# A change to a kernel

A Trainium2 kernel in raw Bass. Each change is traced through the code before it is run; then its result is given, and at the end why.

## The inputs

From the reference program:

~~~python
D_MODEL = 1024
BATCH = 1
SEQ = 512
DEPTH = 1
C_CONV = 512
CONV_WIDTH = 31
RW_HEADS = 8
RW_HEAD_DIM = 64
RW_WIDTH = RW_HEADS * RW_HEAD_DIM
LORA_W = 32
LORA_A = 32
LORA_G = 96
N_BRANCH = 2
PK_HEADS = 8
PK_DIM = 256
PK_HALF = PK_DIM // 2
N_KEYS = 128
N_EXPERTS = N_KEYS * N_KEYS
PK_TOPK = 16
EXPERT_BLOCK = 128
NORM_EPS = 1e-6
LN_EPS = 1e-5
GN_EPS = 64e-5
COL_CONV = 2 * C_CONV
COL_RKV = 3 * RW_WIDTH
COL_LORA = LORA_W + LORA_A + LORA_G
COL_GATE = N_BRANCH * D_MODEL
D_IN = COL_CONV + COL_RKV + COL_LORA + COL_GATE
kernel_name = 'hybrid_conv_rwkv7_peer_block'
_drawn_inputs = setup_inputs
def setup_inputs(seed: int = 0) -> dict:
    key = jax.random.key(seed)
    ks = jax.random.split(key, 40)
    f32 = jnp.float32
    L = DEPTH
    def nrm(k, shape, std):
        return jax.random.normal(k, shape, f32) * std
    def ones_noise(k, shape, base=1.0):
        return base + 0.05 * jax.random.normal(k, shape, f32)
    return {
        'x': jax.random.normal(ks[0], (BATCH, SEQ, D_MODEL), f32),
        'norm_mix_g': ones_noise(ks[1], (L, D_MODEL)),
        'w_in': nrm(ks[2], (L, D_MODEL, D_IN), D_MODEL ** -0.5),
        'conv_dw': nrm(ks[3], (L, CONV_WIDTH, C_CONV), CONV_WIDTH ** -0.5),
        'conv_dw_b': nrm(ks[4], (L, C_CONV), 0.02),
        'conv_ln_g': ones_noise(ks[5], (L, C_CONV)),
        'conv_ln_b': nrm(ks[6], (L, C_CONV), 0.02),
        'conv_pw': nrm(ks[7], (L, C_CONV, D_MODEL), C_CONV ** -0.5),
        'conv_pw_b': nrm(ks[8], (L, D_MODEL), 0.02),
        'rw_mu': jax.random.uniform(ks[9], (L, COL_RKV + COL_LORA), f32),
        'rw_w0': jax.random.uniform(ks[10], (L, RW_WIDTH), f32, -5.0, -1.0),
        'rw_w2': nrm(ks[11], (L, LORA_W, RW_WIDTH), 0.3 * LORA_W ** -0.5),
        'rw_a0': nrm(ks[12], (L, RW_WIDTH), 0.1),
        'rw_a2': nrm(ks[13], (L, LORA_A, RW_WIDTH), LORA_A ** -0.5),
        'rw_g2': nrm(ks[14], (L, LORA_G, RW_WIDTH), LORA_G ** -0.5),
        'rw_k_k': ones_noise(ks[15], (L, RW_WIDTH), 0.85),
        'rw_k_a': ones_noise(ks[16], (L, RW_WIDTH)),
        'rw_r_k': nrm(ks[17], (L, RW_HEADS, RW_HEAD_DIM), 0.1),
        'rw_gn_g': ones_noise(ks[18], (L, RW_WIDTH)),
        'rw_gn_b': nrm(ks[19], (L, RW_WIDTH), 0.02),
        'rw_w_o': nrm(ks[20], (L, RW_WIDTH, D_MODEL), RW_WIDTH ** -0.5),
        'w_out': nrm(ks[21], (L, D_MODEL, D_MODEL), D_MODEL ** -0.5),
        'norm_ffn_g': ones_noise(ks[22], (L, D_MODEL)),
        'peer_wq': nrm(ks[23], (L, D_MODEL, PK_HEADS * PK_DIM), D_MODEL ** -0.5),
        'peer_keys': nrm(ks[24], (L, PK_HEADS, 2, N_KEYS, PK_HALF), PK_HALF ** -0.5),
        'peer_u': nrm(ks[25], (L, N_EXPERTS, D_MODEL), D_MODEL ** -0.5),
        'peer_v': nrm(ks[26], (L, N_EXPERTS, D_MODEL), 0.25),
        'norm_f_g': ones_noise(ks[27], (D_MODEL,)),
    }
def setup_inputs(seed=0):
    import zlib
    import numpy as np
    out = dict(_drawn_inputs(seed))
    spreads = {}
    factors = {'conv_dw_b': 3.136,
     'conv_ln_b': 4.842,
     'conv_pw_b': 3.677,
     'rw_w2': 5.589,
     'rw_a0': 3.529,
     'rw_k_k': 12.095,
     'rw_gn_g': 3.119,
     'rw_gn_b': 15.329,
     'conv_ln_g': 3.101,
     'norm_ffn_g': 3.207}
    for name, (base, spread) in spreads.items():
        noise = np.random.default_rng([zlib.crc32(name.encode()), seed]).standard_normal(out[name].shape)
        drawn = base * np.exp(spread * noise) if base else spread * noise
        out[name] = __import__('jax').numpy.asarray(drawn.astype(out[name].dtype))
    for name, factor in factors.items():
        out[name] = (out[name] * factor).astype(out[name].dtype)
    return out
~~~

## The kernel

This version passes the check below. Parts that the changes do not touch are left out, as marked.

~~~python
from contextlib import ExitStack
import numpy as np
import concourse.bass as bass
from concourse import mybir
F32 = mybir.dt.float32
F32R = mybir.dt.float32r
U32 = mybir.dt.uint32
ALU = mybir.AluOpType
ACT = mybir.ActivationFunctionType
AX = mybir.AxisListType
P = 128
D, T = 1024, 512
DC = D // P
CB = 512 // P
TAPS = 31
HEADS, HD = 8, 64
CHUNK = 64
TT = T // P
LW, LA, LG = 32, 32, 96
PKH, TOPK, NK = 8, 16, 128
NORM_EPS, LN_EPS, GN_EPS = 1e-6, 1e-5, 64e-5
C_ID, C_M1024, C_M512, C_HEAD1, C_HEADM, C_STRICT, C_INCL, C_E1, C_E1T, C_E2, C_E4, C_E8, C_E16, C_E32, \
    C_IOTA = range(15)
NCONST = 15
VEC = [("gmix", DC), ("dw", CB * TAPS), ("dwb", CB), ("lng", CB), ("lnb", CB), ("pwb", DC), ("mu", 12),
       ("mua", 1), ("mub", 1), ("w0", CB), ("a0", CB), ("kk", CB), ("ka", CB), ("rk", CB), ("gng", CB),
       ("gnb", CB), ("gffn", DC), ("gf", DC), ("eps", 3)]
VOFF = {}
# ... lines 29 to 32 left out
NVEC = _o
W_RKV, W_CONV, W_MIX, W_OUT, W_Q = 0, 12, 20, 44, 52
NW = 68
WRAW, WSPL = 4, 2
MIX_ORDER = [("a", 0), ("b", 0), ("a", 1), ("b", 1)]
for _d in range(DC):
    MIX_ORDER += [("p", _d)] + ([("a", _d + 2), ("b", _d + 2)] if _d + 2 < DC else [])
G = 4
PRE = 2
NG = NK // G
T_W = 32
NTB = T // T_W
NPRE = PRE * NG
KB = 1024
def build(nc, xT, consts, reset, vecs, wlora, wall, w2a2, g2, keysT, uT, v_tab, w_dram, g_dram, yT):
    def at(name, kb, shape, dt=F32):
        return nc.alloc_sbuf_tensor_at(name, shape, dt, offset=16512 + int(kb * KB))
# ... lines 50 to 59 left out
    lgs = at("lgs", 70, [LG, T])
    glu = at("glu", 72, [P, CB, TAPS - 1 + T])
    cy = at("cy", 81, [P, CB, T])
    w2a2_s = at("w2a2_s", 89, [LW + LA, 512])
    g2_s = at("g2_s", 91, [LG, 512])
# ... lines 65 to 74 left out
    rs = at("rs", 179, [P, T])
# ... lines 76 to 109 left out
    yt = r_in
    bonus = k_in
    cyH = at("cyH", 125, [P, CB, T], F32R)
    cyL = at("cyL", 133, [P, CB, T], F32R)
    oH = at("oH", 157, [P, CB, T], F32R)
# ... lines 115 to 117 left out
    sga = at("sga", 60, [P, 2, T])
    sgw = at("sgw", 64, [P, 2, T])
    ma = at("ma", 68, [P, T])
    mb = at("mb", 72, [P, T])
    mm_ = at("mm_", 74, [P, T])
    xr = at("xr", 76, [P, 2, T])
    gsq = at("gsq", 189, [P, T])
    h2H = at("h2H", 93, [P, DC, T], F32R)
    h2L = at("h2L", 109, [P, DC, T], F32R)
    qt = at("qt", 44, [P, 2, T])
    keys = at("keys", 48, [P, 2 * PKH, NK])
    tv = at("tv", 56, [P, TT, 2, PKH, TOPK])
    ti = at("ti", 60, [P, TT, 2, PKH, TOPK], U32)
# ... lines 131 to 164 left out
    def C(i):
        return cst[:, i, :]
    def vc(name, i=0, n=1, rows=P):
        o = VOFF[name] + i
        return vec[0:rows, o:o + n]
    def bc1(a, n):
        return a.unsqueeze(2).broadcast_to([P, a.shape[1], n, a.shape[2]])
    def bc2(a, n):
        return a.unsqueeze(3).broadcast_to([P, a.shape[1], a.shape[2], n])
    def bc(col, n):
        return col.unsqueeze(2).broadcast_to([P, col.shape[1], n])
    with ExitStack() as ctx:
        def sem(name):
            return ctx.enter_context(nc.semaphore(name))
        bank = [ctx.enter_context(nc.psum_tensor(f"bank{i}", [P, 512], F32)) for i in range(8)]
        filled = [sem(f"bank{i}_filled") for i in range(8)]
# ... lines 181 to 190 left out
        h_new, h_high, h_split = sem("h_new"), sem("h_high"), sem("h_split")
        sq_ready, sq_used = sem("sq_ready"), sem("sq_used")
        zero_ready = sem("zero_ready")
        shift_ready, rkv_ready = sem("shift_ready"), sem("rkv_ready")
        lora_shifted, lora_ready = sem("lora_shifted"), sem("lora_ready")
        conv_out, conv_last, cy_sq = sem("conv_out"), sem("conv_last"), sem("cy_sq")
        cy_norm, cy_sig, cy_ready = sem("cy_norm"), sem("cy_sig"), sem("cy_ready")
        kn_root = sem("kn_root")
        dec_sig, cum_ready, exps_ready, kn_ready, sqk_ready = (sem(n) for n in [
            "dec_sig", "cum_ready", "exps_ready", "kn_ready", "sqk_ready"])
        a_sig, rk_ready, feats_ready, state_ready, sdec_ready = (sem(n) for n in [
            "a_sig", "rk_ready", "feats_ready", "state_ready", "sdec_ready"])
        hl_again, ysq_ready, o_ready, h_again = (sem(n) for n in ["hl_again", "ysq_ready", "o_ready", "h_again"])
# ... lines 204 to 213 left out
        uh_ready, ul_ready, scores_done, gelu_ready = (sem(n) for n in [
            "uh_ready", "ul_ready", "scores_done", "gelu_ready"])
        act_ready, ah_ready, al_ready = sem("act_ready"), sem("ah_ready"), sem("al_ready")
        vh_ready, vl_ready, unit_done, sweep_done, acc_added = (sem(n) for n in [
            "vh_ready", "vl_ready", "unit_done", "sweep_done", "acc_added"])
        y_ready, y_stored = sem("y_ready"), [sem(f"y{i}_stored") for i in range(2)]
        block = ctx.enter_context(nc.Block())
        def wait_filled(eng, name):
            eng.wait_ge(filled[turn[name][0]], turn[name][1])
        def wait_taken(eng, name):
            eng.wait_ge(taken[turn[name][0]], turn[name][2])
        def fill_sem(name):
            return filled[turn[name][0]]
        def take_sem(name):
            return taken[turn[name][0]]
        def ps(name):
            return bank[turn[name][0]]
        @block.tensor
        def _(pe):
            def begin(name, b):
                if takes[b]:
                    pe.wait_ge(taken[b], takes[b])
                fills[b] += 1
                takes[b] += 1
                turn[name] = (b, fills[b], takes[b])
                return bank[b]
            def mm(out, lhsT, rhs, start=True, stop=True):
                return pe.matmul(out, lhsT, rhs, start=start, stop=stop, skip_group_check=True)
            def mm3(out, lH, lL, rH, rL, first, last):
                mm(out, lH, rH, first, False)
                mm(out, lH, rL, False, False)
                return mm(out, lL, rH, False, last)
            def project(name, b, n, xH, xL, splits=None):
                o = begin(name, b)
                pe.wait_ge(wl_ready, n + 1)
                for c in range(DC):
                    if splits is not None:
                        pe.wait_ge(h_split, splits + c + 1)
                    last = mm3(o[:, :], wH[:, n % WSPL, c, :], wL[:, n % WSPL, c, :], xH[:, c, :], xL[:, c, :],
                               c == 0, c == DC - 1)
                last.then_inc(fill_sem(name), 1)
            def mean_square(name, b, sqt, nth):
                o = begin(name, b)
                fills[b] -= 1
                for c in range(DC):
                    pe.wait_ge(sq_ready, nth * DC + c + 1)
                    mm(o[:, :], C(C_M1024), sqt[:, c % 2, :], c == 0, c == DC - 1).then_inc(sq_used, 1)
            pe.wait_ge(s_cst, 48)
            mean_square("ms1", 0, sq, 0)
# ... lines 263 to 266 left out
                    pe.wait_ge(h_split, c + 1)
                    last = mm3(o[0:n, :], wloH[:, c, lo:lo + n], wloL[:, c, lo:lo + n], hH[:, c, :], hL[:, c, :],
                               c == 0, c == DC - 1)
                last.then_inc(fill_sem(name), 1)
            for n in range(W_MIX):
                project(f"w{n}", (3, 1)[n % 2], n, hH, hL)
            def conv_stats():
                o = begin("cmean", 2)
                for i in range(CB):
                    if i < CB - 1:
                        pe.wait_ge(conv_out, i + 1)
                    else:
                        pe.wait_ge(conv_last, 1)
                    last = mm(o[:, :], C(C_M512), cy[:, i, :], i == 0, i == CB - 1)
                last.then_inc(filled[2], 1)
                pe.wait_ge(hl_again, DC)
                mix_block(0)
                mix_block(1)
                o = begin("cvar", 2)
                for i in range(CB):
                    pe.wait_ge(cy_sq, i + 1)
                    last = mm(o[:, :], C(C_M512), glu[:, i, 0:T], i == 0, i == CB - 1)
                last.then_inc(filled[2], 1)
            pe.wait_ge(lora_ready, 2)
            pe.wait_ge(s_small, 32)
            ring = [0]
            def tile_bank():
                ring[0] += 1
                return ring[0] % 5
            def low_rank(t):
                ts_ = slice(t * P, (t + 1) * P)
                for name, r0, r1 in (("zw", 0, LW), ("za", LW, LW + LA)):
                    o = begin(f"{name}{t}", tile_bank())
                    for i in range(CB):
                        last = mm(o[:, i * P:(i + 1) * P], w2a2_s[r0:r1, i * P:(i + 1) * P], lwa[r0:r1, ts_])
                    last.then_inc(fill_sem(f"{name}{t}"), 1)
            def head_sum(name, s, t):
                o = begin(f"{name}{t}", tile_bank())
                pe.wait_ge(s, t + 1)
                mm(o[:, :], C(C_HEAD1), sqh[:, :, :].rearrange("p a b -> p (a b)")).then_inc(
                    fill_sem(f"{name}{t}"), 1)
            def token_major(t):
                pe.wait_ge(feats_ready, t + 1)
                for name, src in (("nkt", nkt[:, t % 2]), ("v", v_in[:, :, t * P:(t + 1) * P]),
                                  ("be", be[:, t % 2]), ("ke", ke[:, t % 2])):
                    o = begin(f"{name}T{t}", tile_bank())
                    for i in range(CB):
                        last = pe.transpose(o[:, i * P:(i + 1) * P], src[:, i, :], C(C_ID))
                    last.then_inc(fill_sem(f"{name}T{t}"), 1)
            def products(t):
                pe.wait_ge(feats_ready, t + 1)
                f = {"n": nkt, "b": bh, "k": kh, "r": rt}
                for name, l, r in (("M", "n", "b"), ("MT", "b", "n"), ("ak", "k", "n"), ("rb", "b", "r"),
                                   ("rq", "k", "r")):
                    for par in range(2):
                        rows = slice(HD * par, HD * par + HD)
                        o = begin(f"{name}{par}_{t}", tile_bank())
                        for i in range(CB):
                            last = mm(o[:, i * P:(i + 1) * P], f[l][rows, t % 2, i, :], f[r][rows, t % 2, i, :])
                        last.then_inc(fill_sem(f"{name}{par}_{t}"), 1)
            def invert(t):
                for lv in range(5):
                    for par in range(2):
                        o = begin(f"X{lv}{par}_{t}", tile_bank())
                        wait_taken(pe, f"MT{par}_{t}")
                        wait_taken(pe, f"M{par}_{t}" if lv == 0 else f"N{lv - 1}{par}_{t}")
                        for i in range(4):
                            last = mm(o[:, i * P:(i + 1) * P], lt[:, par, i, :], nn[:, par, i, :])
# ... lines 335 to 410 left out
            for t in range(TT):
# ... lines 412 to 423 left out
                if more:
                    token_major(t + 1)
            def mix_block(k):
                kind, d = MIX_ORDER[k]
                n = W_MIX + k
                if kind != "p":
                    project(f"g{kind}{d}", 3 if kind == "a" else 4, n, hH, hL)
                    return
                pe.wait_ge(wl_ready, n + 1)
                for name, b, c0, xH, xL in ((f"pw{d}", 5, 0, cyH, cyL), (f"wo{d}", 6, CB, oH, oL)):
                    o = begin(name, b)
                    for c in range(CB):
                        last = mm3(o[:, :], wH[:, n % WSPL, c0 + c, :], wL[:, n % WSPL, c0 + c, :],
                                   xH[:, c, :], xL[:, c, :], c == 0, c == CB - 1)
                    last.then_inc(fill_sem(name), 1)
            conv_stats()
            wait_taken(pe, f"Y{2 * TT - 1}")
            for i in range(CB):
                o = begin(f"gmean{i}", 0)
                mm(o[:, :], C(C_HEADM), yt[:, i, :]).then_inc(filled[0], 1)
                if i in (1, 3):
                    mix_block(2 + i // 2)
                o = begin(f"gvar{i}", 1)
                pe.wait_ge(ysq_ready, i + 1)
                mm(o[:, :], C(C_HEADM), gsq[:, :]).then_inc(filled[1], 1)
                o = begin(f"gate{i}", 2)
                mm(o[:, :], g2_s[:, i * P:(i + 1) * P], lgs[:, :]).then_inc(filled[2], 1)
            pe.wait_ge(o_ready, CB)
            pe.wait_ge(cy_ready, CB)
            for k in range(4, len(MIX_ORDER)):
                mix_block(k)
            pe.wait_ge(mix_ready, 2 * DC)
            for d in range(DC):
                project(f"wout{d}", 3 + d % 2, W_OUT + d, mixH, mixL)
            mean_square("ms2", 7, sq2, 1)
            def key_scores(m):
                o = begin(f"sc{m}", 1 + m % 2)
                wait_taken(pe, f"q{m}")
                pe.wait_ge(s_keys, 16)
                for t in range(TT):
                    last = mm(o[:, t * P:(t + 1) * P], qt[:, m % 2, t * P:(t + 1) * P], keys[:, m, :])
                last.then_inc(fill_sem(f"sc{m}"), 1)
# ... lines 466 to 470 left out
            def scores(n, s, quarter=None):
                if not quarter:
                    pe.wait_ge(ul_ready, n + 1)
                    pe.wait_ge(gelu_ready, n + 1)
                for c in range(DC) if quarter is None else (2 * quarter, 2 * quarter + 1):
                    last = mm3(bank[4 + s][:, :], uH[:, s, c, :], uL[:, s, c, :], h2H[:, c, :], h2L[:, c, :],
                               c == 0, c == DC - 1)
                if c == DC - 1:
                    last.then_inc(scores_done, 1)
# ... lines 480 to 519 left out
            def group(q, par, more):
                for sweep in range(2):
                    for g in range(G):
                        unit(q, par, G * sweep + g)
                    if more:
                        scores(NPRE + 2 * (q + 1) + sweep, sweep)
# ... lines 526 to 549 left out
            def load_u(row, slot):
                src = uT[row] if isinstance(row, int) else uT[bass.ds(row, 1)].rearrange("o p c n -> p (o c) n")
                sp.dma_start(uraw[:, slot, :, :], src).then_inc(u_loaded[slot], 16)
            def pre_row(i, j):
                return 2 * G * i + G * (j // 2) + j % 2
            def load_v(q, u):
                g, half = u % G, u // G
                sp.dma_start(vraw[:, half, g, :], v_tab[bass.ds((G * q + g) * P, P), half * 512:(half + 1) * 512]
                             ).then_inc(v_loaded[u], 16)
            def load_wg(q, par):
                sp.dma_start(wg[:, par], w_dram[:, :, bass.ds(q * G, G), :].rearrange("b p e t -> p b e t")
                             ).then_inc(wg_loaded[par], 16)
                sp.dma_start(gl[:, par], g_dram[bass.ds(q * PRE, PRE)].rearrange("n p t -> p n t")
                             ).then_inc(wg_loaded[par], 16)
            def store_g(n, s):
                sp.wait_ge(gelu_ready, n + 3)
                dst = g_dram[n] if isinstance(n, int) else g_dram[bass.ds(n, 1)].rearrange("n p t -> p (n t)")
                sp.dma_start(dst, ge[:, s, :]).then_inc(g_stored[s], 16)
# ... lines 568 to 578 left out
            def beside_w(i, last):
                for j in range(4):
                    n = NPRE // 2 + 4 * i + j
                    sp.wait_ge(ul_ready, n + 1)
                    load_u(G * (j // 2) + PRE + j % 2 if last else pre_row(NPRE // 8 + i + 1, j), j)
                    if j % 2:
                        sp.wait_ge(wst_ready, 2 + 16 * i + 8 * (j // 2) + 8)
                        b = j // 2
                        sp.dma_start(w_dram[bass.ds(2 * i + b, 1)].rearrange("b p e t -> p (b e) t"),
                                     wst[:, b, :, :]).then_inc(wst_stored[b], 16)
                    store_g(n, j % 2)
# ... lines 590 to 597 left out
            def group_loads(q, par, more):
                for s in range(2):
                    if more:
                        sp.wait_ge(ul_ready, NPRE + 2 * q + s + 1)
                        load_u(G * (q + 2) + PRE + s, 2 * par + s)
                    for u in range(4 * s, 4 * s + 4):
                        sp.wait_ge(vl_ready, 2 * G * q + u + 1)
                        load_v(q + 1, u)
                    if s == 0 and more:
                        sp.wait_ge(act_ready, G * q + G)
                        load_wg(q + 2, par)
# ... lines 609 to 618 left out
        def _(act):
            def fn(out, in_, f, **kw):
                return act.activation(out, in_, f, **kw)
            def root(out, name, k):
                return fn(out, ps(name)[:, :], ACT.Sqrt, bias=vc("eps", k))
            def wjob(n):
                if n < W_MIX:
                    return f"w{n}"
                if n < W_OUT:
                    kind, d = MIX_ORDER[n - W_MIX]
                    return {"a": "ga", "b": "gb", "p": "wo"}[kind] + str(d)
                return f"wout{n - W_OUT}" if n < W_Q else f"q{n - W_Q}"
            def split_h(n):
                if n >= NW:
                    return
                act.wait_ge(w_loaded[n % WRAW], 16 * (n // WRAW + 1))
                if n >= WSPL:
                    wait_filled(act, wjob(n - WSPL))
                fn(wH[:, n % WSPL, :, :], wraw[:, n % WRAW, :, :], ACT.Copy).then_inc(wh_ready, 1)
# ... lines 638 to 680 left out
            def conv_squares():
                for i in range(CB):
                    if i < CB - 1:
                        act.wait_ge(cy_norm, i + 1)
                    else:
                        wait_taken(act, "cmean")
                    fn(glu[:, i, 0:T], cy[:, i, :], ACT.Square).then_inc(cy_sq, 1)
            def decay_and_a(t):
                for name, dst, col in (("zw", ld, "w0"), ("za", aa, "a0")):
                    wait_filled(act, f"{name}{t}")
                    if t:
                        act.wait_ge(feats_ready, t)
                    for i in range(CB):
                        last = fn(dst[:, i, :], ps(f"{name}{t}")[:, i * P:(i + 1) * P], ACT.Sigmoid,
                                  bias=vc(col, i))
                    last.then_inc(take_sem(f"{name}{t}"), 1)
            def kk_squares(t):
                act.wait_ge(kn_ready, t + 1)
                if t:
                    wait_filled(act, f"rk{t - 1}")
                fn(sqh[:, :, :], kn[:, :, :], ACT.Square).then_inc(sqk_ready, 1)
            def root_and_exps(t):
                wait_taken(act, f"kn{t}")
                fn(be[:, t % 2], be[:, t % 2], ACT.Sqrt).then_inc(kn_root, 1)
                act.wait_ge(cum_ready, t + 1)
                fn(em[:, :, :], bb[:, :, :], ACT.Exp, scale=-1.0)
                fn(ep[:, :, :], bb[:, :, :], ACT.Exp)
                fn(ex[:, :, :], ex[:, :, :], ACT.Exp).then_inc(exps_ready, 1)
            def token_copies(t):
                for name, dst in (("nkt", nkt_tok), ("v", v_tok), ("be", be_tok), ("ke", ke_tok)):
                    wait_filled(act, f"{name}T{t}")
                    if t >= 2:
                        wait_filled(act, f"Y{2 * t - 3}")
                    fn(dst[:, t % 2, :], ps(f"{name}T{t}")[:, :], ACT.Copy).then_inc(take_sem(f"{name}T{t}"), 1)
            def chunk_copies(c):
                rows = slice(CHUNK * (c % 2), CHUNK * (c % 2) + CHUNK)
                wait_filled(act, f"SA{c}")
                if c:
                    wait_filled(act, f"Y{c - 1}")
                fn(sa[rows, :], ps(f"SA{c}")[rows, :], ACT.Copy).then_inc(take_sem(f"SA{c}"), 1)
                wait_filled(act, f"Y{c}")
                fn(yt[:, :, c * CHUNK:(c + 1) * CHUNK],
                   ps(f"Y{c}")[:, 0:CB * CHUNK].rearrange("p (a b) -> p a b", b=CHUNK), ACT.Copy).then_inc(
                       take_sem(f"Y{c}"), 1)
            decay_and_a(0)
# ... lines 726 to 728 left out
            for t in range(TT):
# ... lines 730 to 733 left out
                if t:
                    wait_filled(act, f"Y{2 * t - 1}")
                fn(w1t[:, :, :], ps(f"W1{t}")[:, :].rearrange("p (a b) -> p a b", b=P), ACT.Copy).then_inc(
                    take_sem(f"W1{t}"), 1)
                wait_filled(act, f"MV{t}")
                fn(mv[:, :], ps(f"MV{t}")[:, :], ACT.Copy).then_inc(take_sem(f"MV{t}"), 1)
                if more:
                    kk_squares(t + 1)
# ... lines 742 to 746 left out
                    token_copies(t + 1)
            split_h(W_MIX)
            split_h(W_MIX + 1)
            for c in range(DC):
                fn(hH[:, c, :], h[:, c, :], ACT.Copy).then_inc(h_again, 1)
            conv_squares()
            def gate(k):
                kind, d = MIX_ORDER[k]
                name = f"g{kind}{d}"
                wait_filled(act, name)
                if d >= 2:
                    act.wait_ge(mix_ready, 2 * (d - 1))
                fn((sga if kind == "a" else sgw)[:, d % 2, :], ps(name)[:, :], ACT.Sigmoid).then_inc(
                    take_sem(name), 1)
                split_h(W_MIX + k + 2)
            gate(0)
            gate(1)
            wait_filled(act, "cvar")
            root(rs[:, :], "cvar", 1).then_inc(take_sem("cvar"), 1)
            for i in range(CB):
                wait_taken(act, f"gmean{i}")
                fn(gsq[:, :], yt[:, i, :], ACT.Square).then_inc(ysq_ready, 1)
                if i in (1, 3):
                    gate(2 + i // 2)
                wait_filled(act, f"gvar{i}")
                if i:
                    wait_taken(act, f"gate{i - 1}")
                root(ma[:, :], f"gvar{i}", 2).then_inc(take_sem(f"gvar{i}"), 1)
            for i in range(CB):
                act.wait_ge(cy_norm, CB - 1 + i + 1)
                fn(glu[:, i, 0:T], cy[:, i, :], ACT.Sigmoid).then_inc(cy_sig, 1)
            for k in range(4, len(MIX_ORDER)):
                if MIX_ORDER[k][0] == "p":
                    wait_filled(act, f"wo{MIX_ORDER[k][1]}")
                    split_h(W_MIX + k + 2)
                else:
                    gate(k)
            for d in range(DC):
                wait_filled(act, f"wout{d}")
                split_h(W_OUT + d + 2)
            for c in range(DC):
                wait_taken(act, f"wout{c}")
                if c >= 2:
                    act.wait_ge(sq_used, DC + c - 1)
                fn(sq2[:, c % 2, :], x1[:, c, :], ACT.Square).then_inc(sq_ready, 1)
            act.wait_ge(sq_used, 2 * DC)
            root(rs2[:, :], "ms2", 0).then_inc(take_sem("ms2"), 1)
            for c in range(DC):
                act.wait_ge(h_new, DC + c + 1)
                fn(h2H[:, c, :], h2f[:, c % 2, :], ACT.Copy).then_inc(h_high, 1)
            for m in range(2 * PKH):
                wait_filled(act, f"q{m}")
                if m >= 2:
                    wait_filled(act, f"sc{m - 2}")
                fn(qt[:, m % 2, :], ps(f"q{m}")[:, :], ACT.Copy).then_inc(take_sem(f"q{m}"), 1)
                split_h(W_Q + m + 2)
            def u_high(n, lap, slot):
                act.wait_ge(u_loaded[slot], 16 * lap + 16)
                if not (isinstance(n, int) and n < 2):
                    act.wait_ge(scores_done, n - 1)
                fn(uH[:, slot % 2, :, :], uraw[:, slot, :, :], ACT.Copy).then_inc(uh_ready, 1)
            def gelu(n, s):
                act.wait_ge(scores_done, n + 1)
                fn(ge[:, s, :], bank[4 + s][:, :], ACT.Gelu).then_inc(gelu_ready, 1)
            def ahead(n0, i, j):
                u_high(n0 + 4 * i + j + 1, n0 // 4 + i + (j + 1) // 4, (j + 1) % 4)
# ... lines 813 to 828 left out
            for t in range(TT):
                for j, name in enumerate(("e1", "e2", "gt")):
                    wait_filled(act, f"{name}T{t}")
                    fn(et[:, j, t * P:(t + 1) * P], ps(f"{name}T{t}")[:, 0:P], ACT.Copy).then_inc(
                        take_sem(f"{name}T{t}"), 1)
            act.sem_inc(wst_ready, 2)
            def w_batches(i, j):
                for b in range(4):
                    act.wait_ge(wmm_done, 4 + 16 * i + 4 * j + b + 1)
                    o = 4 * (4 * (j % 2) + b)
                    fn(wst[:, j // 2, :, o:o + 4].rearrange("p e t -> p t e"),
                       bank[6 + b % 2][:, :].rearrange("p (t e) -> p t e", t=4), ACT.Copy).then_inc(wst_ready, 1)
            def beside_w(i, first):
                for j in range(4):
                    if not first and j % 2 == 0:
                        act.wait_ge(wst_stored[j // 2], 16 * i)
                    w_batches(i, j)
                    ahead(NPRE // 2, i, j + 1)
                    act.wait_ge(g_stored[j % 2], 16 * (NPRE // 4 + 2 * i + j // 2))
                    gelu(NPRE // 2 + 4 * i + j, j % 2)
# ... lines 849 to 852 left out
            def a_high(q, par, g):
                act.wait_ge(act_ready, G * q + g + 1)
                fn(aH[:, par * G + g, :], af[:, g % 2, :], ACT.Copy).then_inc(ah_ready, 1)
            def v_high(q, u):
                act.wait_ge(v_loaded[u], 16 * q + 16)
                if not (isinstance(q, int) and q == 0 and u < 4):
                    prev_q, pu = (q, u - 4) if u >= 4 else (q - 1, u + 4)
                    if pu % G == G - 1:
                        act.wait_ge(sweep_done, 8 * prev_q + 4 * (pu // G) + 4)
                    else:
                        act.wait_ge(unit_done, 6 * prev_q + 3 * (pu // G) + pu % G + 1)
                fn(vH[:, u % 4, :], vraw[:, u // G, u % G, :], ACT.Copy).then_inc(vh_ready, 1)
            def own_gelu(q, s):
                if isinstance(q, int) and q == 0:
                    act.wait_ge(g_stored[s], 16 * NPRE // 2)
                else:
                    act.wait_ge(act_ready, G * (q - 1) + PRE + s + 1)
                gelu(NPRE + 2 * q + s, s)
# ... lines 871 to 905 left out
        def _(dve):
            count = [0]
            def tick(ins):
                count[0] += 1
                ins.then_inc(dve_order, 1)
            def after():
                dve.wait_ge(dve_order, count[0])
            tt, tsc, stt = dve.tensor_tensor, dve.tensor_scalar, dve.scalar_tensor_tensor
            def split_l(n):
                if n >= NW:
                    return
                dve.wait_ge(wh_ready, n + 1)
                tt(wL[:, n % WSPL, :, :], wraw[:, n % WRAW, :, :], wH[:, n % WSPL, :, :], ALU.subtract).then_inc(
                    wl_ready, 1)
# ... lines 920 to 988 left out
            def flat(a):
                return a.rearrange("p a b -> p (a b)")
            def masked(name, dst, mask, par):
                wait_filled(dve, name)
                m = C(mask).unsqueeze(1).broadcast_to([P, 4, P])
                tt(dst, ps(name)[:, :].rearrange("p (a b) -> p a b", b=P), m, ALU.mult).then_inc(take_sem(name), 1)
# ... lines 995 to 1045 left out
            def masks_and_inverse(t):
# ... lines 1047 to 1067 left out
                for lv in range(5):
# ... lines 1069 to 1071 left out
                    for par in range(2):
                        for name, dst in ((f"N{lv}{par}_{t}", nn[:, par]), (f"NT{lv}{par}_{t}", nt[:, s, par])):
# ... lines 1074 to 1076 left out
                            wait_filled(dve, f"NT{lv}{par}_{t}")
                            tt(dst, ps(name)[:, :].rearrange("p (a b) -> p a b", b=P), dst, ALU.add).then_inc(
                                take_sem(name), 1)
            def new_state(c):
# ... lines 1081 to 1090 left out
                for par in range(2):
                    rows = slice(HD * par, HD * par + HD)
                    ins = tt(state[rows, :, rows],
                             ps(f"ST{c}")[rows, :].rearrange("p (a b) -> p a b", b=P)[:, :, rows],
                             sdec[rows, :, rows], ALU.add)
                ins.then_inc(take_sem(f"ST{c}"), 1)
            decays(0)
            keys_and_rates(0)
# ... lines 1099 to 1111 left out
            split_l(W_MIX + 1)
            dve.wait_ge(conv_out, CB - 1)
            dve.wait_ge(conv_last, 1)
            wait_filled(dve, "cmean")
            for i in range(CB):
                tt(cy[:, i, :], cy[:, i, :], ps("cmean")[:, :], ALU.subtract).then_inc(
                    cy_norm if i < CB - 1 else take_sem("cmean"), 1)
            wait_taken(dve, "cmean")
            split_l(W_MIX + 2)
            split_l(W_MIX + 3)
            wait_taken(dve, "cvar")
            tick(dve.reciprocal(rs[:, :], rs[:, :]))
            after()
            for i in range(CB):
                tick(tt(cy[:, i, :], cy[:, i, :], rs[:, :], ALU.mult))
                after()
                tsc(cy[:, i, :], cy[:, i, :], vc("lng", i), vc("lnb", i), ALU.mult, ALU.add).then_inc(cy_norm, 1)
            for i in range(CB):
                wait_filled(dve, f"gmean{i}")
                tt(yt[:, i, :], yt[:, i, :], ps(f"gmean{i}")[:, :], ALU.subtract).then_inc(take_sem(f"gmean{i}"), 1)
                if i in (1, 3):
                    split_l(W_MIX + 4 + i // 2)
                wait_taken(dve, f"gvar{i}")
                tick(dve.reciprocal(ma[:, :], ma[:, :]))
                after()
                tick(tt(yt[:, i, :], yt[:, i, :], ma[:, :], ALU.mult))
                after()
                tick(tsc(yt[:, i, :], yt[:, i, :], vc("gng", i), vc("gnb", i), ALU.mult, ALU.add))
                after()
                tick(tt(yt[:, i, :], yt[:, i, :], bonus[:, i, :], ALU.add))
                after()
                wait_filled(dve, f"gate{i}")
                tt(yt[:, i, :], yt[:, i, :], ps(f"gate{i}")[:, :], ALU.mult).then_inc(take_sem(f"gate{i}"), 1)
                wait_taken(dve, f"gate{i}")
                tick(dve.tensor_copy(oH[:, i, :], yt[:, i, :]))
                after()
                tt(oL[:, i, :], yt[:, i, :], oH[:, i, :], ALU.subtract).then_inc(o_ready, 1)
            for i in range(CB):
                dve.wait_ge(cy_sig, i + 1)
                tick(tt(cy[:, i, :], cy[:, i, :], glu[:, i, 0:T], ALU.mult))
                after()
                tick(dve.tensor_copy(cyH[:, i, :], cy[:, i, :]))
                after()
                tt(cyL[:, i, :], cy[:, i, :], cyH[:, i, :], ALU.subtract).then_inc(cy_ready, 1)
            dve.wait_ge(o_ready, CB)
            for k in range(4, len(MIX_ORDER)):
                kind, d = MIX_ORDER[k]
                if kind != "p":
                    split_l(W_MIX + k + 2)
                    continue
                wait_taken(dve, f"ga{d}")
                wait_filled(dve, f"pw{d}")
                stt(ma[:, :], ps(f"pw{d}")[:, :], vc("pwb", d), sga[:, d % 2, :], ALU.add, ALU.mult).then_inc(
                    take_sem(f"pw{d}"), 1)
                wait_taken(dve, f"gb{d}")
                wait_filled(dve, f"wo{d}")
                tt(mb[:, :], ps(f"wo{d}")[:, :], sgw[:, d % 2, :], ALU.mult).then_inc(take_sem(f"wo{d}"), 1)
                wait_taken(dve, f"pw{d}")
                wait_taken(dve, f"wo{d}")
# ... lines 1171 to 1173 left out
                dve.wait_ge(mix_ready, 2 * d + 1)
                tt(mixL[:, d, :], mm_[:, :], mixH[:, d, :], ALU.subtract).then_inc(mix_ready, 1)
                dve.wait_ge(mix_ready, 2 * d + 2)
                split_l(W_MIX + k + 2)
            for d in range(DC):
                dve.wait_ge(xr_loaded, 16)
                wait_filled(dve, f"wout{d}")
                tt(x1[:, d, :], ps(f"wout{d}")[:, :], x1[:, d, :], ALU.add).then_inc(take_sem(f"wout{d}"), 1)
                split_l(W_OUT + d + 2)
            wait_taken(dve, "ms2")
            tick(dve.reciprocal(rs2[:, :], rs2[:, :]))
            after()
            for c in range(DC + 1):
# ... lines 1187 to 1190 left out
                if c:
                    dve.wait_ge(h_high, DC + c)
                    tt(h2L[:, c - 1, :], h2f[:, (c - 1) % 2, :], h2H[:, c - 1, :], ALU.subtract).then_inc(h_split, 1)
            for m in range(2 * PKH):
                split_l(W_Q + m + 2)
                hd, half = m // 2, m % 2
                wait_filled(dve, f"sc{m}")
                S = [ps(f"sc{m}")[:, t * P:(t + 1) * P] for t in range(TT)]
# ... lines 1199 to 1203 left out
                for t in range(TT):
                    tick(dve.max_index(ti[:, t, half, hd, 0:8], v8[t], S[t]))
                    ins = dve.match_replace(scr[:, t, :], v8[t], S[t], -3.0e38)
                    if t < TT - 1:
                        tick(ins)
                ins.then_inc(take_sem(f"sc{m}"), 1)
                wait_taken(dve, f"sc{m}")
                for t in range(TT):
# ... lines 1212 to 1262 left out
            def u_low(n, slot):
                dve.wait_ge(uh_ready, n + 1)
                tt(uL[:, slot % 2, :, :], uraw[:, slot, :, :], uH[:, slot % 2, :, :], ALU.subtract).then_inc(
                    ul_ready, 1)
# ... lines 1267 to 1278 left out
            def weigh(q, lap, par, g):
                if g == 0:
                    dve.wait_ge(wg_loaded[par], 32 * lap + 32)
                if g >= PRE:
                    dve.wait_ge(gelu_ready, NPRE + 2 * q + g - PRE + 3)
                if not (isinstance(q, int) and q == 0 and g < 2):
                    dve.wait_ge(al_ready, G * q + g - 1)
                src = gl[:, par, g, :] if g < PRE else ge[:, g - PRE, :]
                tt(af[:, g % 2, :].rearrange("p (b t) -> p b t", t=T_W), src.rearrange("p (b t) -> p b t", t=T_W),
                   wg[:, par, :, g, :], ALU.mult).then_inc(act_ready, 1)
            def a_low(q, par, g):
                dve.wait_ge(ah_ready, G * q + g + 1)
                tt(aL[:, par * G + g, :], af[:, g % 2, :], aH[:, par * G + g, :], ALU.subtract).then_inc(al_ready, 1)
            def v_low(q, u):
                dve.wait_ge(vh_ready, 2 * G * q + u + 1)
                tt(vL[:, u % 4, :], vraw[:, u // G, u % G, :], vH[:, u % 4, :], ALU.subtract).then_inc(vl_ready, 1)
            def add_up(q, sweep):
                for j in range(4):
                    dve.wait_ge(sweep_done, 8 * q + 4 * sweep + j + 1)
                    dst = x1[:, 4 * sweep + j, :]
                    tt(dst, bank[j][:, :], dst, ALU.add).then_inc(acc_added, 1)
# ... lines 1300 to 1348 left out
        def _(pool):
            pool.wait_ge(s_cst, 48)
            pool.wait_ge(zero_ready, 1)
            steps = 0
            for i in range(CB - 1):
                wait_taken(pool, f"w{W_CONV + 2 * i + 1}")
                for j in range(TAPS):
                    dst = cy[:, i, :] if j == 0 else tapped[:, j % 2, :]
                    pool.tensor_scalar(dst, glu[:, i, j:j + T], vc("dw", i * TAPS + j), vc("dwb", i) if j == 0 else None,
                                       ALU.mult, *([ALU.add] if j == 0 else [])).then_inc(pool_order, 1)
                    steps += 1
                    if j:
                        pool.wait_ge(pool_order, steps)
                        ins = pool.tensor_tensor(cy[:, i, :], cy[:, i, :], tapped[:, j % 2, :], ALU.add)
                        ins.then_inc(pool_order if j < TAPS - 1 else conv_out, 1)
                        steps += j < TAPS - 1
            for c in range(DC):
                pool.wait_ge(h_again, c + 1)
                pool.tensor_tensor(hL[:, c, :], h[:, c, :], hH[:, c, :], ALU.subtract).then_inc(hl_again, 1)
            pool.wait_ge(hl_again, DC)
            wait_taken(pool, f"ST{2 * TT - 1}")
            pool.wait_ge(conv_out, CB - 1)
            pool.dma_start(x1[:, :, :], xT).then_inc(xr_loaded, 16)
            wait_taken(pool, f"wout{DC - 1}")
            pool.dma_start(keys[:, :, :], keysT).then_inc(s_keys, 16)
            def u_low(n, slot):
                pool.wait_ge(uh_ready, n + 1)
                pool.tensor_tensor(uL[:, slot % 2, :, :], uraw[:, slot, :, :], uH[:, slot % 2, :, :],
                                   ALU.subtract).then_inc(ul_ready, 1)
            u_low(0, 0)
            with pool.Fori(0, NPRE // 8) as i:
                for j in range(4):
                    u_low(4 * i + j + 1, (j + 1) % 4)
            for t in range(TT):
                wait_taken(pool, f"e2T{t}")
            with pool.Fori(0, NPRE // 8) as i:
                pool.tensor_copy(e2s[:, :], et[:, 1, bass.ds(2 * T_W * i, 2 * T_W)]).then_inc(pool_order, 1)
                pool.wait_ge(pool_order, i + steps + 1)
                for j in range(4):
                    for b in range(4):
                        pool.wait_ge(wmm_done, 16 * i + 4 * j + b + 1)
                        pool.sem_inc(batch_begun, 1)
                        for k in range(3):
                            tok = 16 * j + 4 * b + k
                            ins = pool.tensor_scalar(oh2[:, b, k, :], C(C_IOTA), e2s[:, tok:tok + 1], None,
                                                     ALU.is_equal)
                        ins.then_inc(oh2_ready, 1)
                pool.wait_ge(oh2_ready, 16 * i + 16)
def constants():
    i, j = np.arange(P)[:, None], np.arange(P)[None, :]
# ... lines 1399 to 1411 left out
def columns(v):
    return np.asarray(v).reshape(-1, P).T
def kernel(x, norm_mix_g, w_in, conv_dw, conv_dw_b, conv_ln_g, conv_ln_b, conv_pw, conv_pw_b,
# ... lines 1415 to 1418 left out
    def pad(v):
        return np.pad(np.asarray(v), (0, P - len(v)))[:, None]
    def blocks(w):
        w = np.asarray(w)
        return w.reshape(w.shape[0] // P, P, w.shape[1] // P, P).transpose(2, 1, 0, 3)
# ... lines 1424 to 1459 left out
    for name, a in arrays.items():
        arrays[name] = a = np.ascontiguousarray(a)
        args[name] = nc.dram_tensor(name, a.shape, mybir.dt.from_np(a.dtype), kind="ExternalInput").ap()
    args["w_dram"] = nc.dram_tensor("w_dram", (NTB, P, NK, T_W), F32, kind="Internal").ap()
    args["g_dram"] = nc.dram_tensor("g_dram", (NPRE, P, T), F32, kind="Internal").ap()
    args["yT"] = nc.dram_tensor("yT", (DC, P, T), F32, kind="ExternalOutput").ap()
# ... lines 1466 to 1469 left out
~~~

## The check

Each version is built for the chip and then run in the instruction-level simulator with its race detector on. The run must end, and the outputs must be finite and agree with the reference within bounds. A version can fail by a data race, a semaphore race, a deadlock, NaN or inf, wrong values, a read of memory that it has not written, or a refusal by the build. The simulator fills memory that was never written with NaN and refuses most reads of bytes that still belong to an earlier tile.

## Change 1, to the kernel above

~~~diff
--- before.py
+++ after.py
@@ -121,7 +121,8 @@
     mb = at("mb", 72, [P, T])
     mm_ = at("mm_", 74, [P, T])
     xr = at("xr", 76, [P, 2, T])
-    gsq = at("gsq", 189, [P, T])
+    gsq = at("gsq", 173, [P, CB, T])
+    gdev = at("gdev", 181, [P, CB, T])
     h2H = at("h2H", 93, [P, DC, T], F32R)
     h2L = at("h2L", 109, [P, DC, T], F32R)
     qt = at("qt", 44, [P, 2, T])
@@ -194,6 +195,7 @@
         shift_ready, rkv_ready = sem("shift_ready"), sem("rkv_ready")
         lora_shifted, lora_ready = sem("lora_shifted"), sem("lora_ready")
         conv_out, conv_last, cy_sq = sem("conv_out"), sem("conv_last"), sem("cy_sq")
+        cy_part, o_new, o_high = sem("cy_part"), sem("o_new"), sem("o_high")
         cy_norm, cy_sig, cy_ready = sem("cy_norm"), sem("cy_sig"), sem("cy_ready")
         kn_root = sem("kn_root")
         dec_sig, cum_ready, exps_ready, kn_ready, sqk_ready = (sem(n) for n in [
@@ -217,6 +219,7 @@
         vh_ready, vl_ready, unit_done, sweep_done, acc_added = (sem(n) for n in [
             "vh_ready", "vl_ready", "unit_done", "sweep_done", "acc_added"])
         y_ready, y_stored = sem("y_ready"), [sem(f"y{i}_stored") for i in range(2)]
+        GROUP_BANKS = (0, 1, 5, 6)
         block = ctx.enter_context(nc.Block())
         def wait_filled(eng, name):
             eng.wait_ge(filled[turn[name][0]], turn[name][1])
@@ -270,23 +273,6 @@
                 last.then_inc(fill_sem(name), 1)
             for n in range(W_MIX):
                 project(f"w{n}", (3, 1)[n % 2], n, hH, hL)
-            def conv_stats():
-                o = begin("cmean", 2)
-                for i in range(CB):
-                    if i < CB - 1:
-                        pe.wait_ge(conv_out, i + 1)
-                    else:
-                        pe.wait_ge(conv_last, 1)
-                    last = mm(o[:, :], C(C_M512), cy[:, i, :], i == 0, i == CB - 1)
-                last.then_inc(filled[2], 1)
-                pe.wait_ge(hl_again, DC)
-                mix_block(0)
-                mix_block(1)
-                o = begin("cvar", 2)
-                for i in range(CB):
-                    pe.wait_ge(cy_sq, i + 1)
-                    last = mm(o[:, :], C(C_M512), glu[:, i, 0:T], i == 0, i == CB - 1)
-                last.then_inc(filled[2], 1)
             pe.wait_ge(lora_ready, 2)
             pe.wait_ge(s_small, 32)
             ring = [0]
@@ -436,18 +422,38 @@
                         last = mm3(o[:, :], wH[:, n % WSPL, c0 + c, :], wL[:, n % WSPL, c0 + c, :],
                                    xH[:, c, :], xL[:, c, :], c == 0, c == CB - 1)
                     last.then_inc(fill_sem(name), 1)
-            conv_stats()
+            o = begin("cmean", 2)
+            for i in range(CB):
+                if i < CB - 1:
+                    pe.wait_ge(conv_out, i + 1)
+                else:
+                    pe.wait_ge(conv_last, 1)
+                last = mm(o[:, :], C(C_M512), cy[:, i, :], i == 0, i == CB - 1)
+            last.then_inc(filled[2], 1)
             wait_taken(pe, f"Y{2 * TT - 1}")
+            for i, b in enumerate(GROUP_BANKS):
+                o = begin(f"gmean{i}", b)
+                mm(o[:, :], C(C_HEADM), yt[:, i, :]).then_inc(filled[b], 1)
+            pe.wait_ge(hl_again, DC)
+            mix_block(0)
+            mix_block(1)
+            o = begin("cvar", 2)
             for i in range(CB):
-                o = begin(f"gmean{i}", 0)
-                mm(o[:, :], C(C_HEADM), yt[:, i, :]).then_inc(filled[0], 1)
-                if i in (1, 3):
-                    mix_block(2 + i // 2)
-                o = begin(f"gvar{i}", 1)
+                pe.wait_ge(cy_sq, i + 1)
+                last = mm(o[:, :], C(C_M512), glu[:, i, 0:T], i == 0, i == CB - 1)
+            last.then_inc(filled[2], 1)
+            for i, b in enumerate(GROUP_BANKS):
+                o = begin(f"gvar{i}", b)
                 pe.wait_ge(ysq_ready, i + 1)
-                mm(o[:, :], C(C_HEADM), gsq[:, :]).then_inc(filled[1], 1)
-                o = begin(f"gate{i}", 2)
-                mm(o[:, :], g2_s[:, i * P:(i + 1) * P], lgs[:, :]).then_inc(filled[2], 1)
+                mm(o[:, :], C(C_HEADM), gsq[:, i, :]).then_inc(filled[b], 1)
+            mix_block(2)
+            for i, b in enumerate((2, 7)):
+                o = begin(f"gate{i}", b)
+                mm(o[:, :], g2_s[:, i * P:(i + 1) * P], lgs[:, :]).then_inc(filled[b], 1)
+            mix_block(3)
+            for i, b in ((2, 2), (3, 7)):
+                o = begin(f"gate{i}", b)
+                mm(o[:, :], g2_s[:, i * P:(i + 1) * P], lgs[:, :]).then_inc(filled[b], 1)
             pe.wait_ge(o_ready, CB)
             pe.wait_ge(cy_ready, CB)
             for k in range(4, len(MIX_ORDER)):
@@ -750,6 +756,9 @@
             for c in range(DC):
                 fn(hH[:, c, :], h[:, c, :], ACT.Copy).then_inc(h_again, 1)
             conv_squares()
+            for i in range(CB):
+                wait_taken(act, f"gmean{i}")
+                fn(gsq[:, i, :], yt[:, i, :], ACT.Square).then_inc(ysq_ready, 1)
             def gate(k):
                 kind, d = MIX_ORDER[k]
                 name = f"g{kind}{d}"
@@ -764,17 +773,16 @@
             wait_filled(act, "cvar")
             root(rs[:, :], "cvar", 1).then_inc(take_sem("cvar"), 1)
             for i in range(CB):
-                wait_taken(act, f"gmean{i}")
-                fn(gsq[:, :], yt[:, i, :], ACT.Square).then_inc(ysq_ready, 1)
-                if i in (1, 3):
-                    gate(2 + i // 2)
                 wait_filled(act, f"gvar{i}")
-                if i:
-                    wait_taken(act, f"gate{i - 1}")
-                root(ma[:, :], f"gvar{i}", 2).then_inc(take_sem(f"gvar{i}"), 1)
+                root(gdev[:, i, :], f"gvar{i}", 2).then_inc(take_sem(f"gvar{i}"), 1)
+            gate(2)
             for i in range(CB):
                 act.wait_ge(cy_norm, CB - 1 + i + 1)
                 fn(glu[:, i, 0:T], cy[:, i, :], ACT.Sigmoid).then_inc(cy_sig, 1)
+            gate(3)
+            for i in range(CB):
+                act.wait_ge(o_new, i + 1)
+                fn(oH[:, i, :], yt[:, i, :], ACT.Copy).then_inc(o_high, 1)
             for k in range(4, len(MIX_ORDER)):
                 if MIX_ORDER[k][0] == "p":
                     wait_filled(act, f"wo{MIX_ORDER[k][1]}")
@@ -1116,6 +1124,9 @@
             for i in range(CB):
                 tt(cy[:, i, :], cy[:, i, :], ps("cmean")[:, :], ALU.subtract).then_inc(
                     cy_norm if i < CB - 1 else take_sem("cmean"), 1)
+            for i in range(CB):
+                wait_filled(dve, f"gmean{i}")
+                tt(yt[:, i, :], yt[:, i, :], ps(f"gmean{i}")[:, :], ALU.subtract).then_inc(take_sem(f"gmean{i}"), 1)
             wait_taken(dve, "cmean")
             split_l(W_MIX + 2)
             split_l(W_MIX + 3)
@@ -1127,32 +1138,27 @@
                 after()
                 tsc(cy[:, i, :], cy[:, i, :], vc("lng", i), vc("lnb", i), ALU.mult, ALU.add).then_inc(cy_norm, 1)
             for i in range(CB):
-                wait_filled(dve, f"gmean{i}")
-                tt(yt[:, i, :], yt[:, i, :], ps(f"gmean{i}")[:, :], ALU.subtract).then_inc(take_sem(f"gmean{i}"), 1)
-                if i in (1, 3):
-                    split_l(W_MIX + 4 + i // 2)
+                wait_taken(dve, f"gmean{i}")
                 wait_taken(dve, f"gvar{i}")
-                tick(dve.reciprocal(ma[:, :], ma[:, :]))
-                after()
-                tick(tt(yt[:, i, :], yt[:, i, :], ma[:, :], ALU.mult))
+                tick(dve.reciprocal(gdev[:, i, :], gdev[:, i, :]))
+                after()
+                tick(tt(yt[:, i, :], yt[:, i, :], gdev[:, i, :], ALU.mult))
                 after()
                 tick(tsc(yt[:, i, :], yt[:, i, :], vc("gng", i), vc("gnb", i), ALU.mult, ALU.add))
                 after()
                 tick(tt(yt[:, i, :], yt[:, i, :], bonus[:, i, :], ALU.add))
                 after()
+                if i == 1:
+                    split_l(W_MIX + 4)
                 wait_filled(dve, f"gate{i}")
-                tt(yt[:, i, :], yt[:, i, :], ps(f"gate{i}")[:, :], ALU.mult).then_inc(take_sem(f"gate{i}"), 1)
+                ins = tt(yt[:, i, :], yt[:, i, :], ps(f"gate{i}")[:, :], ALU.mult)
+                ins.then_inc(take_sem(f"gate{i}"), 1)
                 wait_taken(dve, f"gate{i}")
-                tick(dve.tensor_copy(oH[:, i, :], yt[:, i, :]))
-                after()
+                dve.sem_inc(o_new, 1)
+            split_l(W_MIX + 5)
+            for i in range(CB):
+                dve.wait_ge(o_high, i + 1)
                 tt(oL[:, i, :], yt[:, i, :], oH[:, i, :], ALU.subtract).then_inc(o_ready, 1)
-            for i in range(CB):
-                dve.wait_ge(cy_sig, i + 1)
-                tick(tt(cy[:, i, :], cy[:, i, :], glu[:, i, 0:T], ALU.mult))
-                after()
-                tick(dve.tensor_copy(cyH[:, i, :], cy[:, i, :]))
-                after()
-                tt(cyL[:, i, :], cy[:, i, :], cyH[:, i, :], ALU.subtract).then_inc(cy_ready, 1)
             dve.wait_ge(o_ready, CB)
             for k in range(4, len(MIX_ORDER)):
                 kind, d = MIX_ORDER[k]
@@ -1365,6 +1371,13 @@
             for c in range(DC):
                 pool.wait_ge(h_again, c + 1)
                 pool.tensor_tensor(hL[:, c, :], h[:, c, :], hH[:, c, :], ALU.subtract).then_inc(hl_again, 1)
+            for i in range(CB):
+                pool.wait_ge(cy_sig, i + 1)
+                pool.tensor_tensor(cy[:, i, :], cy[:, i, :], glu[:, i, 0:T], ALU.mult).then_inc(cy_part, 1)
+                pool.wait_ge(cy_part, 2 * i + 1)
+                pool.tensor_copy(cyH[:, i, :], cy[:, i, :]).then_inc(cy_part, 1)
+                pool.wait_ge(cy_part, 2 * i + 2)
+                pool.tensor_tensor(cyL[:, i, :], cy[:, i, :], cyH[:, i, :], ALU.subtract).then_inc(cy_ready, 1)
             pool.wait_ge(hl_again, DC)
             wait_taken(pool, f"ST{2 * TT - 1}")
             pool.wait_ge(conv_out, CB - 1)
~~~

### Trace

1. Hunks in order:
   - Addresses: `gsq` grows from one [P, T] slice at 189 to [P, CB, T] at 173. The new `gdev` is [P, CB, T] at 181.
   - Semaphores and banks: `cy_part`, `o_new` and `o_high` are added, and `GROUP_BANKS = (0, 1, 5, 6)`.
   - PE: `conv_stats` is removed. The new order is cmean (bank 2), gmean0..3 (banks 0, 1, 5, 6), ga0 and gb0, cvar (bank 2), gvar0..3 (same four banks), ga1, gate0/1 (banks 2 and 7), gb1, gate2/3 (banks 2 and 7).
   - ACT: four squares go into `gsq` ahead of `gate(0)`. Roots go to `gdev`, `gate(2)` and `gate(3)` move, and ACT now makes `oH`.
   - DVE: the gmean subtractions move up, `gdev` replaces `ma`, `split_l` calls move, and the `oL` loop is separate. The cy product is removed.
   - Pool: the cy product, `cyH` and `cyL` move here.

2. Byte ranges. One [P, 512] fp32 slice is 2 KiB per partition. `gsq` spans 173 to 181: slice 0 at 173-175, slice 1 at 175-177, slice 2 at 177-179, slice 3 at 179-181. `gdev` spans 181 to 189. `oH` at 157 spans 157 to 165. The printed line `rs = at("rs", 179, [P, T])` spans 179 to 181. So `gsq[:, 3, :]` and `rs` are the same bytes. Whether their lives are disjoint is traced in steps 3 to 5. Other occupants of 173 to 189 are in left-out lines and are not judged.

3. Writers of 179-181 on ACT, in program order. After `conv_squares()` the loop runs `fn(gsq[:, i, :], yt[:, i, :], ACT.Square).then_inc(ysq_ready, 1)`, and i = 3 writes the range and brings `ysq_ready` to 4. Then come `gate(0)` and `gate(1)`, then `wait_filled(act, "cvar")`, then `root(rs[:, :], "cvar", 1)`, which overwrites the range. The `wait_filled(act, f"gvar{i}")` lines come only after that root.

4. Readers on PE, in program order. gmean0..3, `mix_block(0)`, `mix_block(1)`, then the cvar matmuls ending in `last.then_inc(filled[2], 1)`. Only then do the gvar matmuls run: i = 0 reads `gsq` slice 0 into bank 0, i = 1 slice 1 into bank 1, i = 2 slice 2 into bank 5, i = 3 slice 3 into bank 6. So the read of 179-181 is issued after the very increment that releases the ACT root.

5. Does any wait order the gvar3 read before the `rs` write? ACT's waits up to the root are gmean taken, ga0 and gb0 filled, the split_h waits (`w_loaded`, and `wait_filled` on ga0 and gb0 for `split_h(W_MIX + 2)` and `split_h(W_MIX + 3)`), and cvar filled. All are satisfied by work that precedes gvar3 on PE. In the other direction, could the root be ordered before gvar3? gvar3 waits for bank 6's earlier takes (through gmean3, by DVE) and `ysq_ready` 4. Neither needs the root. The two accesses are therefore unordered either way. The Trainium skill's overview says engines run in parallel and synchronize only through semaphores, so program position on two engines gives nothing.

6. A second access to the same bytes: DVE runs `wait_taken(dve, "cvar")` and then `dve.reciprocal(rs[:, :], rs[:, :])`. That also waits only on cvar's take, so it too is unordered with the gvar3 read. If PE is late, gvar3 averages the deviation of the conv norm (or its reciprocal) in place of squares for the last two heads, which also makes wrong values possible. In the version before, `gsq` lay at 189, away from `rs`, so its root met no such reader.

7. Can a deadlock stop the run before that point? cmean needs `conv_out` and `conv_last`, which come from earlier work. gmean needs the last Y taken by ACT, which precedes `conv_squares`. DVE subtracts cmean first, then gmean. ACT's squares follow gmean's takes. `mix_block(0)` and `mix_block(1)` use weights from `split_l(W_MIX)` (its call is in left-out lines) and the printed `split_l(W_MIX + 1)`. cvar needs `cy_sq` 4, which ACT issues before it waits on ga0. No cycle appears up to the root and gvar3.

8. After it: `mix_block(2)` needs `split_l(W_MIX + 2)`, run on DVE before its `cvar` wait and fed by `gate(0)`. `mix_block(3)` needs `split_l(W_MIX + 3)`, fed by `gate(1)`. gate2 on bank 2 needs gate0's take, reached on DVE at i = 0. DVE's `split_l(W_MIX + 4)` at i = 1 needs `split_h(W_MIX + 4)`, which `gate(2)` issues once ga1 is filled. `gate(3)` feeds `split_l(W_MIX + 5)`. No cycle is found.

9. PSUM turns: `begin` waits all earlier takes on each bank, so gvar0..3 wait for gmean's takes on 0, 1, 5, 6, gate0 for cvar's on 2, and gate2/3 for gate0/1's. Different engines do not meet in a bank there.

10. `o_new`: DVE does `wait_taken(dve, f"gate{i}")` before `dve.sem_inc(o_new, 1)`. The take is attached to the multiply, so `yt` is complete before ACT copies it to `oH`; `o_high` then orders the `oL` subtraction. This closes.

11. Pool: i = 0 makes `cy_part` 1 then 2, and i = 3 makes 7 then 8. The waits `2 * i + 1` and `2 * i + 2` match, and `cy_sig` covers the `glu` writes. Its operands are SBUF only, as the skill's PSUM page requires of GpSimd. These waits also cover the GPSIMD page's warning that successive Pool instructions are no barrier. Closed.

12. `gdev` in place: the root's take, then reciprocal, then `tick`/`after` before the multiply. Closed at the semaphore level.

13. Ranking: the overlap of `gsq` slice 3 with `rs` comes from two printed addresses, and the conflicting accesses have no ordering path on any schedule. The race detector should report ACT's `rs` write against PE's gvar3 read (or DVE's reciprocal against it) before any output is compared. Altered values would only follow from the same fault. The forecast is a data race in SBUF.

Verdict before the run: it fails with a data race (chance of passing: 3 in 100).

### Result

The version read memory that it had not written, or went out of bounds.

~~~text
RuntimeError: Attempt to read data for sbuf tensor gsq_123 (id: 80) accessed memory that's potentially conflicting with
  - rs_74 (line 49, 
~~~

## Trying a fix

Steps 2 to 5 found this fault: `gsq` slice 3 at 179-181 is `rs`, the `rs_74` of the message, and the read of `gsq_123` (its id is 80) is the gvar3 matmul. The message is cut after `line 49`. The conv root needs bytes of its own; 189, which the old `gsq` left, fits.

~~~diff
--- before.py
+++ after.py
@@ -124,4 +124,5 @@
     gsq = at("gsq", 173, [P, CB, T])
     gdev = at("gdev", 181, [P, CB, T])
+    crs = at("crs", 189, [P, T])
     h2H = at("h2H", 93, [P, DC, T], F32R)
     h2L = at("h2L", 109, [P, DC, T], F32R)
@@ -772,5 +773,5 @@
             gate(1)
             wait_filled(act, "cvar")
-            root(rs[:, :], "cvar", 1).then_inc(take_sem("cvar"), 1)
+            root(crs[:, :], "cvar", 1).then_inc(take_sem("cvar"), 1)
             for i in range(CB):
                 wait_filled(act, f"gvar{i}")
@@ -1132,8 +1133,8 @@
             split_l(W_MIX + 3)
             wait_taken(dve, "cvar")
-            tick(dve.reciprocal(rs[:, :], rs[:, :]))
+            tick(dve.reciprocal(crs[:, :], crs[:, :]))
             after()
             for i in range(CB):
-                tick(tt(cy[:, i, :], cy[:, i, :], rs[:, :], ALU.mult))
+                tick(tt(cy[:, i, :], cy[:, i, :], crs[:, :], ALU.mult))
                 after()
                 tsc(cy[:, i, :], cy[:, i, :], vc("lng", i), vc("lnb", i), ALU.mult, ALU.add).then_inc(cy_norm, 1)
~~~

The conv root, its reciprocal and its readers move to 189-191, beside `gdev` at 181-189, so nothing writes slice 3 of `gsq` before gvar3 reads it. The root still follows `gate(0)` and `gate(1)`, as the old first write at 189 did. The left-out tiles likely leave 173 to 189 free, but the early squares and `gdev` may meet one still in use, a fault that the first stop would have hidden. That is the main risk. Chance of passing: 71 in 100.

The patched version passed the check.

The pass bears out the overlap and the move to `crs`; the patched version was not run on a chip. It cures the fault and adds no wait, at the price of 189-191. The message names no instruction, so gvar3 is inferred from the code. "nothing writes slice 3" is too wide: `ACT.Square` writes it. That left-out tiles "likely leave 173 to 189 free" was a guess. No printed line shows another place to mend.

## Why change 1 failed

The stated check decides the case: most reads of bytes that another tile holds are refused. Before the change, `gsq` itself lay at 189, clear of the conv root's tile.

A chip would be at risk too: engines synchronize only through semaphores, as the Trainium skill's overview says, and none orders root and gvar3, so the variance of the last two heads can be wrong (not run).

The trace in hindsight. Steps 2 to 6 hold on a recount.

Step 13 went wrong: "The race detector should report ACT's `rs` write against PE's gvar3 read (or DVE's reciprocal against it) before any output is compared." It assumed that a missing order shows up first as a race and weighed only that against wrong values. The stated check also "refuses most reads of bytes that still belong to an earlier tile". `gsq` and `rs` are two separate `at(...)` tensors on one range, and step 4 already had the read of one issued after the increment that lets the other be written. That made the ownership refusal a rival outcome, and the trace never considered it.

Which of the two reports comes first may also depend on timing, since step 5 rightly finds no order. The wrong values of step 6 are a consequence of the same overlap, not a second fault; the patched version keeps both addresses but no longer puts the conv deviation in `rs`.

To carry over. When a scratch buffer at a fixed address grows, compare its last slice with every named tensor on those bytes and follow both lives across engines. If the other name can be written between the buffer's own write and its last read, expect this simulator's ownership refusal, and where no wait orders the two accesses, a race as a possible outcome too.
